# A change to a kernel

A Trainium2 kernel in raw Bass. Each change is traced through the code before it is run; then its result is given, and at the end why.

## The inputs

From the reference program:

~~~python
D_MODEL = 1024
BATCH = 1
SEQ = 256
DEPTH = 1
HEAD_DIM = 64
MOBA_HEADS = 8
DSA_HEADS = 8
N_HEADS = MOBA_HEADS + DSA_HEADS
MIX_WIDTH = N_HEADS * HEAD_DIM
MOBA_WIDTH = MOBA_HEADS * HEAD_DIM
DSA_WIDTH = DSA_HEADS * HEAD_DIM
MOBA_BLOCK = 256
MOBA_TOPK = 3
IDX_HEADS = 4
IDX_DIM = 64
DSA_TOPK_MAX = 256
N_BUCKETS = 32
MAX_DISTANCE = 4096
PEER_HEADS = 8
PEER_NKEYS = 128
PEER_EXPERTS = PEER_NKEYS * PEER_NKEYS
PEER_DKEY = 256
PEER_TOPK = 16
Q_CHUNK = 128
T_CHUNK = 128
EPS = 1e-6
PROJ_SIZES = (MOBA_WIDTH, MOBA_WIDTH, MOBA_WIDTH, DSA_WIDTH, DSA_WIDTH, DSA_WIDTH,
              IDX_HEADS * IDX_DIM, IDX_DIM, IDX_HEADS)
PROJ_WIDTH = 3 * MOBA_WIDTH + 3 * DSA_WIDTH + IDX_HEADS * IDX_DIM + IDX_DIM + IDX_HEADS
DEPTH_2 = 2
N_MIXERS = 2
ROPE_THETA = 10000.0
NORM_EPS = 1e-6
Q_BLOCK = 128
NSA_Q_HEADS = D_MODEL // HEAD_DIM
NSA_KV_HEADS = 4
NSA_GROUP = NSA_Q_HEADS // NSA_KV_HEADS
CMP_BLOCK = 32
CMP_STRIDE = 16
CMP_HIDDEN = 4 * HEAD_DIM
SEL_BLOCK = 64
def setup_inputs(seed=0):
    out = dict(first_inputs(seed))
    for name, value in second_inputs(seed + 1).items():
        if name != "x":
            out[name + "_2"] = value
    return out
def setup_inputs(seed=0):
    import zlib
    import numpy as np
    out = dict(_drawn_inputs(seed))
    spreads = {}
    factors = {'norm_attn': 7.068,
     'norm_ffn': 6.368,
     'norm_final': 7.559,
     'nsa_phi_b1_2': 44.17,
     'nsa_phi_b2_2': 41.144,
     'swa_sinks_2': 12.721,
     'ada_b_2': 3.611,
     'norm_g_2': 2.931,
     'nsa_cmp_pe_2': 4.271}
    for name, (base, spread) in spreads.items():
        noise = np.random.default_rng([zlib.crc32(name.encode()), seed]).standard_normal(out[name].shape)
        drawn = base * np.exp(spread * noise) if base else spread * noise
        out[name] = __import__('jax').numpy.asarray(drawn.astype(out[name].dtype))
    for name, factor in factors.items():
        out[name] = (out[name] * factor).astype(out[name].dtype)
    return out
~~~

## The kernel

This version passes the check below. Parts that the changes do not touch are left out, as marked.

~~~python
from contextlib import ExitStack
import numpy as np
import concourse.bass as bass
from concourse import mybir
F32 = mybir.dt.float32
BF16 = mybir.dt.bfloat16
I32 = mybir.dt.int32
U32 = mybir.dt.uint32
ALU = mybir.AluOpType
ACT = mybir.ActivationFunctionType
AX = mybir.AxisListType.X
P = 128
D = 1024
DB = D // P
T = 256
# ... lines 16 to 20 left out
SLOTS = 8
PEER_HEADS, NKEYS, TOPK = 8, 128, 16
# ... lines 23 to 36 left out
FIRST_CHUNK = {}
CHUNKS = 0
# ... lines 39 to 41 left out
SH1, SC1, G1, SH2, SC2, G2 = range(6)
ADA_VECS = 18
ADA_CHUNKS = ADA_VECS * DB
# ... lines 45 to 89 left out
A_P = 14848
A_PT = 16896
A_REL = 18944
A_SCORE = 19968
A_WIK = 21504
A_E = 22048
A_TAB = 22816
A_R = 22832
# ... lines 98 to 103 stand in the diff
A_EQ = 24576
A_VALS = 24064
A_IDXF = 23808
A_SMALL = 22528
SMALL_BLOCK = A_SMALL // T
ROPES2 = ([(m, "r", 0) for m in (0, 1, *range(4, 12))] + [(m, "k", par) for m in range(12, 16) for par in range(2)])
# ... lines 110 to 138 left out
def two_blocks(nc, a):
    ctx = ExitStack()
    with ctx:
        def sb(name, shape, dt=F32):
            return ctx.enter_context(nc.sbuf_tensor(name, shape, dt))
# ... lines 144 to 147 left out
        S = Sem()
        arena = sb("arena", [P, NKEYS * T])
        ring = sb("ring", [P, SLOTS, D])
        ada_ring = sb("ada_ring", [P, 2, D])
        ada_acc = sb("ada_acc", [P, D])
        X = sb("X", [P, TT, D])
        HT = sb("HT", [P, DB, T])
# ... lines 155 to 161 left out
        csilu = sb("csilu", [P, 2, DB])
        ctmp = sb("ctmp", [P, 2, DB])
        ada_b = sb("ada_b", [P, ADA_VECS, DB])
        norms = sb("norms", [P, 10, DB])
        mod = sb("mod", [P, ADA_VECS, DB])
        scl = sb("scl", [P, 6, DB])
        gate = sb("gate", [P, 4, DB])
        iw = sb("iw", [P, 2, 4])
        negmax = sb("negmax", [P, 2, 4])
        sums = sb("sums", [P, 2, 4])
        rsum = sb("rsum", [P, 2, 4])
# ... lines 173 to 179 stand in the diff
        ident = const[:, C_IDENT:C_IDENT + P]
        ones = const[:, C_ONES:C_ONES + P]
        iota = const[:, C_IOTA:C_IOTA + P]
        iota16 = const[:, C_IOTA16:C_IOTA16 + 16]
        rot = const[:, C_ROT:C_ROT + P]
        flip = const[:, C_FLIP:C_FLIP + P]
        def A(first, *shape):
            n = int(np.prod(shape))
            v = arena[:, first:first + n]
            if len(shape) == 2:
                return v.rearrange("p (a b) -> p a b", a=shape[0])
            if len(shape) == 3:
                return v.rearrange("p (a b c) -> p a b c", a=shape[0], b=shape[1])
            if len(shape) == 4:
                return v.rearrange("p (a b c d) -> p a b c d", a=shape[0], b=shape[1], c=shape[2])
            return v
        XN = A(A_XN, TT, D)
        QK = A(A_QK, 18, T)
        V1 = A(A_V, TT, D)
# ... lines 199 to 201 left out
        PR = A(A_P, 2, 4, T)
        PT = A(A_PT, 2, 4, 2, P)
        REL = A(A_REL, 4, T)
        SCORE = A(A_SCORE, 2, T)
        WIK = A(A_WIK, DB, 68)
# ... lines 207 to 212 stand in the diff
        COS, SIN = A(A_COS, T), A(A_SIN, T)
        Q2 = A(A_Q, DB, T)
        RAW = A(A_RAW, 3, T)
        KD = A(A_KD, 8, T)
        KC, VC = A(A_KC, 2, T), A(A_VC, 2, T)
# ... lines 218 to 227 left out
        def plan(kinds, unit0, step0):
            steps, unit = [], unit0
            for g in range(4):
                for t in range(TT):
                    ks = kinds(g)
                    for n, kind in enumerate(ks):
                        steps.append(dict(kind=kind, unit=unit, t=t, g=g, n=step0 + len(steps),
                                          first=n == 0, last=n == len(ks) - 1))
                    unit += 1
            return steps
# ... lines 238 to 240 left out
        def width(s):
            return N_CMP if s["kind"] == "cmp" else P * (s["t"] + 1)
        chunk = FIRST_CHUNK
        OUTS = {}
        n_out = 0
        for name, n in [("qk1", 18), ("out1", 8), ("wq", 16), ("u", NKEYS), ("nsa", 16), ("out2", 8),
# ... lines 247 to 252 left out
        block = ctx.enter_context(nc.Block())
        @block.sync
        def _(sp):
            sp.dma_start(cvec[:], a["cvec"]).then_inc(S["c_loaded"], 16)
            sp.dma_start(X[:], a["x"].rearrange("a (t p) d -> p (a t) d", p=P)).then_inc(S["x_loaded"], 16)
            sp.dma_start(const[:], a["const"][:, 0:C_CMP]).then_inc(S["const_loaded"], 16)
            for dst, src in [(ada_b[:], a["ada_b"]), (norms[:], a["norms"])]:
                sp.dma_start(dst, src).then_inc(S["vecs_loaded"], 16)
            sp.dma_start(valid[:], a["const"][:, C_VALID:C_VALID + 4]).then_inc(S["vecs_loaded"], 16)
# ... lines 262 to 292 stand in the diff
                pe.wait_ge(S[f"slot{c % SLOTS}"], more + 16 * (c // SLOTS + 1))
            def chunk_blocks(c, out, rhs, start=True, stop=True, more=0):
                arrived(c, more)
                w = ring[:, c % SLOTS, :]
                for k in range(DB):
                    m = pe.matmul(out, w[:, k * P:(k + 1) * P], rhs(k), start=start and k == 0,
                                  stop=stop and k == DB - 1)
                m.then_inc(S["chunk_used"], 1)
            def out_bank(n, more=None):
                if more is None:
                    if n >= 2:
                        pe.wait_ge(S["out_taken"], n - 1)
                else:
                    pe.wait_ge(S["out_taken"], more + (n - 1))
                return banks[:, 6 + n % 2, 0:T]
            def product(name, n, rhs, chunks_each=1, at=0, out0=0, between=lambda m: None):
                for m in range(n):
                    out = out_bank(OUTS[name] + out0 + m)
                    for q in range(chunks_each):
                        chunk_blocks(chunk[name] + at + m * chunks_each + q, out,
                                     lambda k: rhs(q * DB + k), q == 0, q == chunks_each - 1)
                    between(m)
            def h_rhs(k):
                return HT[:, k, :]
# ... lines 317 to 326 left out
            def ada_columns(v, acc, more=None):
                if more is None:
                    pe.wait_ge(S["ada_used"], ada_done(v))
                    if v:
                        pe.wait_ge(S["mod_ready"], v)
                else:
                    pe.wait_ge(S["ada_used"], more * DB + ada_done(v))
                    pe.wait_ge(S["mod_ready"], more + v)
                for b in range(DB):
                    m = pe.matmul(banks[:, 5, b:b + 1], acc[:, b * P:(b + 1) * P], ones[:, 0:1],
                                  start=True, stop=True)
                m.then_inc(S["ada_summed"], 1)
            def deep(name, chunks, cols, per=1):
                for c in range(chunks):
# ... lines 341 to 349 left out
                    m.then_inc(S["chunk_used"], 1)
            def scores(s, keys, queries):
                n, t, g, kind = s["n"], s["t"], s["g"], s["kind"]
# ... lines 353 to 355 left out
                for j in range(4):
# ... lines 357 to 364 left out
                    if kind in ("sel", "win"):
                        m = pe.matmul(o, ident_b[:], mask_b[:, 0, T - w:T], start=False, stop=True)
                    if kind == "swa":
                        m = pe.matmul(o, ident_b[:], mask_b[:, 1, T - w:T], start=False, stop=True)
                    if kind == "cmp":
# ... lines 370 to 383 left out
            def values(s, vals):
                n, t, g, w, u = s["n"], s["t"], s["g"], width(s), s["unit"]
                pe.wait_ge(S["pt_by_act"], n + 1)
                pe.wait_ge(S["pt_by_dve"], n + 1)
                if s["first"] and u >= 2:
                    pe.wait_ge(S["att_taken"], u - 1)
                kts = -(-w // P)
                for j in range(4):
                    for kt in range(kts):
                        ww = min(P, w - kt * P)
                        m = pe.matmul(banks[half[j % 2], 6 + u % 2, (j // 2) * P:(j // 2 + 1) * P],
                                      vals(s, 4 * g + j, kt)[0:ww], PT[0:ww, n % 2, j, kt, :],
                                      start=s["first"] and j < 2 and kt == 0, stop=s["last"] and kt == kts - 1,
                                      skip_group_check=True)
                m.then_inc(S["values_done"], 1)
            def attention(steps, keys, queries, vals):
                scores(steps[0], keys, queries)
                for i, s in enumerate(steps):
# ... lines 402 to 408 stand in the diff
                        m = pe.transpose(banks[:, 2 * t + b // 4, (b % 4) * P:(b % 4 + 1) * P],
                                         HT[:, b, tile[t]], ident)
                    m.then_inc(S["y_back"], 1)
                if block2:
                    for t in range(TT):
# ... lines 414 to 421 left out
            ada_columns(0, ACC1[:, 0, :])
            ada_columns(1, ACC1[:, 1, :])
# ... lines 424 to 426 left out
            for t in range(TT):
                for k in range(DB):
                    m = pe.matmul(banks[:, 4, t * P:t * P + 68], HT[:, k, tile[t]], WIK[:, k, :],
                                  start=k == 0, stop=k == DB - 1)
            m.then_inc(S["ik_ready"], 1)
            product("qk1", 18, h_rhs)
# ... lines 433 to 446 left out
            deep("v1", 8, D)
            pe.wait_ge(S["v1_taken"], 2)
            for v in range(2, 6):
                ada_columns(v, ACC1[:, v, :])
            pe.wait_ge(S["mod_ready"], 6)
# ... lines 452 to 462 left out
            product("wq", 16, h_rhs)
            pe.wait_ge(S["out_taken"], OUTS["wq"] + 16)
            for t in range(TT):
                for hp in range(16):
                    if t == 0 and hp % 8 == 0:
                        arrived(chunk["subkeys"] + hp // 8)
                    if t == 1 and hp % 4 == 0:
                        pe.wait_ge(S["sk_taken"], hp // 4 + 1)
                    m = pe.matmul(banks[:, hp // 4, (hp % 4) * P:(hp % 4 + 1) * P], QP[:, hp, tile[t]],
                                  ring[:, (chunk["subkeys"] + hp // 8) % SLOTS, (hp % 8) * P:(hp % 8 + 1) * P],
                                  start=True, stop=True)
                    if t == 1 and hp % 8 == 7:
                        m.then_inc(S["chunk_used"], 1)
# ... lines 476 to 495 stand in the diff
                gates(s, s, True)
            with pe.Fori(1, T // 8) as r:
                for s in range(2):
                    gates(s, r * 2 + s)
            pe.wait_ge(S["gates_used"], T // 4)
            v0 = chunk["v"]
            def experts(c, j, first, last, more=0):
                arrived(c, more)
                for b in range(DB):
                    m = pe.matmul(banks[:, b // 2, (b % 2) * T:(b % 2 + 1) * T], ring[:, c % SLOTS, b * P:(b + 1) * P],
                                  j, start=first and b % 2 == 0, stop=last, skip_group_check=True)
# ... lines 507 to 516 stand in the diff
            back_transpose(1, False)
            def rope(units, u0, raw0, more):
                for i, (raw, kind, par) in enumerate(units):
                    u = u0 + i
                    pe.wait_ge(S["out_taken"], raw0 + raw + 1)
                    if u >= 4:
                        pe.wait_ge(S["rope_done"], u - 3)
                    x = RAW[:, raw % 3, :]
                    if kind == "k":
# ... lines 526 to 532 left out
            def roped_product(name, n, units, u0, at=0):
# ... lines 534 to 536 left out
                def between(m):
                    for i, u in by.get(m - 1, []):
                        rope([u], u0 + i, OUTS[name], 0)
                product(name, n, h_rhs, between=between)
                for m in (n - 1,):
                    for i, u in by.get(m, []):
                        rope([u], u0 + i, OUTS[name], 0)
            def mlp(name, norm):
                norm_transpose(norm)
                c0, o0 = chunk["up" + name], OUTS["up" + name]
                with pe.Fori(0, 4) as r:
                    for s in range(SLOTS):
                        out = out_bank(o0 + s, r * SLOTS)
                        chunk_blocks(c0 + s, out, h_rhs, more=r * 16)
                pe.wait_ge(S["hidden_ready"], 32 * (int(name) - 1))
                c0, o0 = chunk["down" + name], OUTS["down" + name]
                with pe.Fori(0, 4) as r:
                    for i in range(2):
                        out = out_bank(o0 + i, r * 2)
                        for q in range(4):
                            chunk_blocks(c0 + 4 * i + q, out, lambda k: HIDDEN[:, q * DB + k, :], q == 0, q == 3,
                                         more=r * 16)
# ... lines 559 to 570 left out
            for kv in range(2):
# ... lines 572 to 577 left out
                for q in range(4):
# ... lines 579 to 589 left out
                    m.then_inc(S["chunk_used"], 1)
# ... lines 591 to 630 left out
            m.then_inc(S["chunk_used"], 1)
# ... lines 632 to 642 left out
        def _(act):
            def square_sums(n, tiles=range(TT)):
# ... lines 645 to 648 left out
                act.activation(small[:, 16 + 2 * n:18 + 2 * n], small[:, 2 * n:2 * n + 2], ACT.Sqrt, scale=1.0 / D,
                               bias=epsc[:]).then_inc(S["rms_ready"], 1)
            def norm(n, k):
# ... lines 652 to 654 left out
                layer, kind = divmod(n, 2)
                act.wait_ge(S["scl_ready"], n + 1)
                for b in (0, 1, 4, 5):
                    act.wait_ge(S["xt_ready"], DB // 2 * n + b // 2 + 1)
                    v = 6 * layer + (SH2 if kind else SH1)
                    act.activation(HT[:, b, :], banks[:, b // 2, (b % 2) * T:(b % 2 + 1) * T], ACT.Identity,
                                   scale=scl[:, n, b:b + 1], bias=mod[:, v, b:b + 1]).then_inc(S["ht_by_act"], 1)
            def take(name, n, dst, func=ACT.Copy, scale=lambda m: 1.0, each=1):
                for m in range(n):
                    act.wait_ge(S["chunk_used"], chunk[name] + each * (m + 1))
                    o = OUTS[name] + m
                    act.activation(dst(m), banks[:, 6 + o % 2, 0:T], func, scale=scale(m)).then_inc(S["out_taken"], 1)
            def exps(s):
# ... lines 668 to 671 left out
                for j in range(4):
                    m = act.activation(PR[:, n % 2, j, 0:w], banks[:, 2 * (n % 2) + j % 2, (j // 2) * T:(j // 2) * T + w],
                                       ACT.Exp, bias=negmax[:, n % 2, j:j + 1], accum_out=sums[:, n % 2, j:j + 1])
                if s["kind"] == "swa":
# ... lines 676 to 687 left out
            def take_values(s, Y):
                n, u = s["n"], s["unit"]
                act.wait_ge(S["values_done"], n + 1)
                act.activation(Y[:, 2 * s["g"]:2 * s["g"] + 2, tile[s["t"]]],
                               banks[:, 6 + u % 2, 0:T].rearrange("p (j c) -> p j c", j=2), ACT.Copy)\
                    .then_inc(S["att_taken"], 1)
            def attention(steps, Y):
                exps(steps[0])
                for i, s in enumerate(steps):
# ... lines 697 to 704 stand in the diff
            act.wait_ge(S["x_loaded"], 16)
            act.wait_ge(S["eps_ready"], 1)
            norm(0, 0)
            act.wait_ge(S["rows_taken"], 1)
            act.dma_start(bias_rows.ap(), A(A_R, ROW_COLS)[0:16, :]).then_inc(S["rows_stored"], 16)
# ... lines 710 to 714 left out
            act.activation(small[:, 42:44], small[:, 40:42], ACT.Sqrt, scale=1.0 / 64, bias=epsc[:]).then_inc(S["ik_rms"], 1)
            act.wait_ge(S["rows_stored"], 16)
            shifted = bass.AP(tensor=bias_rows, offset=0, ap=[[1, P], [ROW_COLS, 16], [1, T]])
            act.dma_start(BIAS, shifted).then_inc(S["bias_loaded"], 16)
            take("qk1", 18, lambda m: QK[:, m, :], scale=lambda m: 0.125 if m < 4 or 8 <= m < 12 else 1.0)
# ... lines 720 to 723 left out
            act.activation(rel[:, :, :, 0:P], banks[:, 0:2, :].rearrange("p a (h c) -> p h a c", h=2)[:, :, :, 0:P], ACT.Relu)\
# ... lines 725 to 727 left out
            act.activation(rel, banks[:, 2:4, :].rearrange("p a (h c) -> p h a c", h=2), ACT.Relu)\
                .then_inc(S["index_taken"], 1)
            act.wait_ge(S["chunk_used"], chunk["v1"] + 8)
# ... lines 731 to 735 left out
            take("out1", 8, lambda m: HT[:, m, :], ACT.Identity, lambda m: mod[:, G1, m:m + 1])
            norm(1, 1)
            take("wq", 16, lambda m: QP[:, m, :])
            for t in range(TT):
                for q in range(4):
                    if t and q % 2:
                        act.wait_ge(S["chunk_used"], chunk["subkeys"] + q // 2 + 1)
# ... lines 743 to 746 left out
            def experts(first, last):
                c0, o0 = chunk["u"], OUTS["u"]
                with act.Fori(first, last) as r:
                    for s in range(SLOTS):
                        act.wait_ge(S["chunk_used"], r * SLOTS + (c0 + s + 1))
                        act.activation(GA[:, bass.ds(r * SLOTS + s, 1), :].rearrange("p o t -> p (o t)"),
                                       banks[:, 6 + (o0 + s) % 2, 0:T], ACT.Gelu).then_inc(S["out_taken"], 1)
            rounds = [0, 3, 5, SMALL_BLOCK // SLOTS]
            for t in range(TT):
                experts(rounds[t], rounds[t + 1])
                act.wait_ge(S["top_shifted"], t + 1)
                top = A(A_SMALL + 512 + t * P, P)
                act.activation(top, top, ACT.Exp).then_inc(S["top_exp"], 1)
# ... lines 760 to 765 stand in the diff
                               scale=mod[:, G2, b:b + 1]).then_inc(S["peer_taken"], 1)
            act.wait_ge(S["y_back"], 2 * TT)
            act.dma_start(A(A_POS, T).bitcast(I32), a["pos"].to_broadcast([P, T])).then_inc(S["pos_loaded"], 16)
            act.dma_start(A(A_NF, D), a["norm_final"].to_broadcast([P, D])).then_inc(S["nf_loaded"], 16)
            act.dma_start(WG, a["wg"]).then_inc(S["wg_loaded"], 16)
            act.dma_start(A(A_SINK, 16), a["sinks"].to_broadcast([P, 16])).then_inc(S["sink_loaded"], 16)
            for dst, src in [(A(A_W2, 2, 2, HD), a["w2"]), (A(A_W2D, 2, 2, HD)[:, :, 0, :], a["w2"][:, 0, :, :]),
                             (A(A_W2D, 2, 2, HD)[:, :, 1, :], a["w2"][:, 0, :, :]), (A(A_PE, 2, 16), a["pe"]),
                             (A(A_B1, 4), a["b1"]), (A(A_B2K, 1), a["b2k"]), (A(A_B2V, HD)[0:1, :], a["b2v"])]:
                act.dma_start(dst, src).then_inc(S["phi_loaded"], 16)
# ... lines 776 to 780 left out
            act.wait_ge(S["branch_gate_ready"], 4)
            norm(2, 3)
            last_unit = {}
            for i, (raw, kind, par) in enumerate(ROPES2):
                last_unit[raw] = i
            for m in range(16):
                act.wait_ge(S["chunk_used"], chunk["nsa"] + m + 1)
                o = OUTS["nsa"] + m
                if m in (2, 3):
                    dst, scale = VC[:, m - 2, :], 1.0
                else:
                    dst, scale = RAW[:, m % 3, :], 0.125 if 4 <= m < 12 else 1.0
                    if m >= 3 and m - 3 in last_unit:
                        act.wait_ge(S["rope_done"], last_unit[m - 3] + 1)
                act.activation(dst, banks[:, 6 + o % 2, 0:T], ACT.Copy, scale=scale).then_inc(S["out_taken"], 1)
                if m == 5:
                    act.wait_ge(S["rope_done"], 2)
                    for kv, src in ((0, KC), (1, VC)):
                        if kv:
                            act.wait_ge(S["out_taken"], OUTS["nsa"] + 4)
                        for par in range(2):
                            for shift in range(2):
                                act.dma_start(Z[half[shift], kv, par::2, 0:T - 1], src[half[par], :, shift:shift + T - 1])\
# ... lines 804 to 807 left out
            act.wait_ge(S["chunk_used"], chunk["nsa_v"] + 4)
            for t in range(TT):
                act.activation(VV[:, t, :], banks[:, t, :], ACT.Copy).then_inc(S["vv_taken"], 1)
            for kv in range(2):
                act.wait_ge(S["pe_taken"], kv + 1)
                for mm in range(2):
                    act.activation(HID[:, 2 * kv + mm, :], banks[:, 2 + mm, 0:60], ACT.Gelu_apprx_tanh,
                                   bias=small[:, 48 + 2 * kv + mm:49 + 2 * kv + mm]).then_inc(S["hid_ready"], 1)
            act.wait_ge(S["cmp_ready"], 1)
            act.activation(A(A_KCC, 60), banks[:, 4, 0:60], ACT.Identity, bias=A(A_B2K, 1)).then_inc(S["cmp_taken"], 1)
            act.activation(A(A_VCC, T)[0:N_CMP, :], banks[0:N_CMP, 5, 0:T], ACT.Copy).then_inc(S["cmp_taken"], 1)
            attention(att2, Y2)
            def branch_out(name, k, each):
                for m in range(DB):
                    act.wait_ge(S["chunk_used"], chunk[name] + each * (m + 1))
# ... lines 823 to 829 left out
            def hidden(name):
                c0, o0, base = chunk["up" + name], OUTS["up" + name], 32 * (int(name) - 2)
                def take_relu(s, n, first=False):
                    act.wait_ge(S["chunk_used"], n + (c0 + s + 1))
                    if not first:
                        act.wait_ge(S["hidden_ready"], n + (base + s - 1))
                    act.activation(RELU[:, s, :], banks[:, 6 + (o0 + s) % 2, 0:T], ACT.Relu).then_inc(S["out_taken"], 1)
                for s in range(2):
                    take_relu(s, 0, True)
                with act.Fori(1, 16) as r:
# ... lines 840 to 847 left out
            for i, (raw, kind, par) in enumerate(ROPES3):
                last_unit[raw] = ROPE2 + i
            for m in range(9):
                act.wait_ge(S["chunk_used"], chunk["swa"] + m + 1)
# ... lines 852 to 854 left out
                act.activation(RAW[:, m % 3, :], banks[:, 6 + o % 2, 0:T], ACT.Copy, scale=0.125 if m else 1.0)\
                    .then_inc(S["out_taken"], 1)
            act.wait_ge(S["chunk_used"], chunk["swa"] + 10)
# ... lines 858 to 864 left out
        @block.vector
        def _(dve):
            links = [0]
            def link(ins):
                links[0] += 1
                ins.then_inc(S["dve_link"], 1)
                dve.wait_ge(S["dve_link"], links[0])
            def ada(v, acc, layer, more=None):
# ... lines 873 to 885 stand in the diff
                        m = dve.tensor_scalar(acc, w, x, None, ALU.mult)
                    m.then_inc(S["ada_used"], 1)
            def mod_column(v):
                dve.wait_ge(S["ada_summed"], v + 1)
                dve.tensor_tensor(mod[:, v, :], banks[:, 5, 0:DB], ada_b[:, v, :], ALU.add).then_inc(S["mod_ready"], 1)
            def scale_column(n, norm_row):
                layer, kind = divmod(n, 2)
                v = 6 * layer + (SC2 if kind else SC1)
                dve.scalar_tensor_tensor(out=scl[:, n, :], in0=mod[:, v, :], scalar=1.0, in1=norms[:, norm_row, :],
                                         op0=ALU.add, op1=ALU.mult).then_inc(S["scl_ready"], 1)
# ... lines 896 to 898 left out
            def norm(n, k):
                normalise(k)
                for t in range(TT):
                    dve.tensor_scalar(XN[:, t, :], X[:, t, :], small[:, 32 + t:33 + t], None, ALU.mult)\
                        .then_inc(S["xn_ready"], 1)
            def shift_banks(n):
                layer, kind = divmod(n, 2)
                v = 6 * layer + (SH2 if kind else SH1)
                dve.wait_ge(S["scl_ready"], n + 1)
                for b in (2, 3, 6, 7):
                    dve.wait_ge(S["xt_ready"], DB // 2 * n + b // 2 + 1)
                    dve.tensor_scalar(HT[:, b, :], banks[:, b // 2, (b % 2) * T:(b % 2 + 1) * T], scl[:, n, b:b + 1],
                                      mod[:, v, b:b + 1], ALU.mult, ALU.add).then_inc(S["ht_by_dve"], 1)
            def maxima(s):
                n, w = s["n"], width(s)
                dve.wait_ge(S["scores_ready"], n + 1)
                src = banks[:, 2 * (n % 2):2 * (n % 2) + 2, :].rearrange("p a (h c) -> p h a c", h=2)[:, :, :, 0:w]
                if s["kind"] != "swa":
                    dve.tensor_reduce(negmax[:, n % 2, :], src, AX, ALU.max, negate=True).then_inc(S["negmax_ready"], 1)
                    return
                sink = A(A_SINK, 16)[:, 4 * s["g"]:4 * s["g"] + 4]
                link(dve.tensor_reduce(dsink[:, n % 2, :], src, AX, ALU.max))
                link(dve.tensor_tensor(dsink[:, n % 2, :], dsink[:, n % 2, :], sink, ALU.max))
                link(dve.tensor_scalar(negmax[:, n % 2, :], dsink[:, n % 2, :], -1.0, None, ALU.mult))
                dve.tensor_tensor(dsink[:, n % 2, :], sink, dsink[:, n % 2, :], ALU.subtract).then_inc(S["negmax_ready"], 1)
            def scale_probs(s):
                n, w, kind = s["n"], width(s), s["kind"]
# ... lines 926 to 964 left out
            dve.wait_ge(S["mod_ready"], 2)
# ... lines 966 to 968 left out
            dve.tensor_tensor(A(A_R, ROW_COLS)[0:16, :], banks[0:16, 4, 0:ROW_COLS],
                              A(A_E, 2 * ROW_COLS)[0:16, ROW_COLS:2 * ROW_COLS], ALU.add).then_inc(S["rows_taken"], 1)
# ... lines 971 to 981 left out
            for t in range(TT):
                src = banks[:, 4, t * P:t * P + 64]
# ... lines 984 to 990 left out
            for t in range(TT):
# ... lines 992 to 1007 left out
                dve.tensor_scalar(sel_b[:, t, 0:w], sc, PICKED / 2, NEG, ALU.is_gt, ALU.mult).then_inc(S["sel_ready"], 1)
            for v in range(2, 6):
                mod_column(v)
            dve.wait_ge(S["mod_ready"], 6)
# ... lines 1012 to 1014 left out
            def residual1(k):
                for t in range(TT):
                    dve.wait_ge(S["y_back"], TT * k + t + 1)
                    y = banks[:, 2 * t:2 * t + 2, :].rearrange("p a b -> p (a b)")
                    dve.tensor_tensor(X[:, t, :], X[:, t, :], y, ALU.add).then_inc(S["x_ready"], 1)
# ... lines 1020 to 1022 left out
            vals, idxf = A(A_VALS, 16, 16), A(A_IDXF, 16, 16)
# ... lines 1024 to 1030 left out
            def top16(src, val, ind):
                link(dve.max(val[:, 0:8], src))
                dve.max_index(ind[:, 0:8], val[:, 0:8], src)
                link(dve.match_replace(src, val[:, 0:8], src, PICKED))
                link(dve.max(val[:, 8:16], src))
                return dve.max_index(ind[:, 8:16], val[:, 8:16], src)
            for t in range(TT):
                dve.wait_ge(S["sk_taken"], 4 * (t + 1))
                for hp in range(16):
                    m = top16(SK[:, t, hp, :], vals[:, hp, :], idx[:, hp, :])
                link(m)
                link(dve.tensor_copy(idxf, idx))
                hv = vals.rearrange("p (h two) k -> p h two k", two=2)
                hi = idxf.rearrange("p (h two) k -> p h two k", two=2)
                link(dve.tensor_tensor(cand, hv[:, :, 0, :].unsqueeze(3).to_broadcast([P, 8, 16, 16]),
                                       hv[:, :, 1, :].unsqueeze(2).to_broadcast([P, 8, 16, 16]), ALU.add))
# ... lines 1047 to 1052 left out
                for i, (op, k) in enumerate([(ALU.logical_shift_right, 4), (ALU.bitwise_and, 15)]):
# ... lines 1054 to 1056 left out
                    link(dve.tensor_tensor(eq, posf.unsqueeze(3).to_broadcast([P, 8, 16, 16]),
                                           iota16.unsqueeze(1).unsqueeze(1).to_broadcast([P, 8, 16, 16]), ALU.is_equal))
                    link(dve.tensor_tensor(eq, eq, hi[:, :, i, :].unsqueeze(2).to_broadcast([P, 8, 16, 16]), ALU.mult))
                    link(dve.tensor_reduce(picks[t][i], eq, AX, ALU.add))
                dve.wait_ge(S["top_exp"], t + 1)
                link(dve.tensor_reduce(small[:, 48:56], tops[t], AX, ALU.add))
                link(dve.reciprocal(small[:, 48:56], small[:, 48:56]))
                link(dve.tensor_tensor(tops[t], tops[t], small[:, 48:56].unsqueeze(2).to_broadcast([P, 8, 16]), ALU.mult))
            for i in range(3):
                for t in range(TT):
                    src = (tops[t] if i == 2 else picks[t][i]).rearrange("p a b -> p (a b)")
                    for r in range(4):
                        for c in range(4):
# ... lines 1070 to 1097 stand in the diff
                dve.tensor_tensor(g, g, banks[:, 4 + s, :].rearrange("p (t j) -> p j t", t=4), ALU.mult)\
                    .then_inc(S["gates_used"], 1)
            dve.wait_ge(S["pick_taken"], 3)
            dve.wait_ge(S["out_taken"], OUTS["u"] + NKEYS)
            onehots(0, 0)
            onehots(1, 1)
            with dve.Fori(0, T // 8 - 1) as r:
                for s in range(2):
                    apply_gates(s, r * 2 + s)
# ... lines 1107 to 1112 stand in the diff
            for t in range(TT):
                dve.scalar_tensor_tensor(out=X[:, t, :], in0=X[:, t, :], scalar=small[:, 32 + t:33 + t], in1=A(A_NF, D),
                                         op0=ALU.mult, op1=ALU.mult).then_inc(S["x_ready"], 1)
            c1 = 6.28125
            c2 = float(np.float32(np.float64(2 * np.pi - c1) // 2 ** -22 * 2 ** -22))
            c3 = float(2 * np.pi - c1 - c2)
# ... lines 1119 to 1122 left out
            link(dve.tensor_scalar(ang, ang, valid[:, 2:3], None, ALU.mult))
            for f in range(2):
                r = A(A_PHASE + 2 * T * f, T)
                link(dve.tensor_scalar(rnd, ang, float(1 / (2 * np.pi)), 0.25 * f, ALU.mult, ALU.add))
                link(dve.tensor_scalar(rnd, rnd, magic, None, ALU.add))
                link(dve.tensor_scalar(rnd, rnd, magic, None, ALU.subtract))
                link(dve.scalar_tensor_tensor(out=r, in0=rnd, scalar=-c1, in1=ang, op0=ALU.mult, op1=ALU.add))
                link(dve.scalar_tensor_tensor(out=r, in0=rnd, scalar=-c2, in1=r, op0=ALU.mult, op1=ALU.add))
                link(dve.scalar_tensor_tensor(out=r, in0=rnd, scalar=-c3, in1=r, op0=ALU.mult, op1=ALU.add))
                if f:
                    link(dve.tensor_scalar(r, r, float(np.pi / 2), None, ALU.add))
                dve.tensor_scalar(r, r, 3.1415925, -3.1415925, ALU.min, ALU.max).then_inc(S["phase_ready"], 1)
            def rope(units, u0, dst, only=None):
                for i, (raw, kind, par) in enumerate(units):
                    if only is not None and i not in only:
                        continue
                    u = u0 + i
                    dve.wait_ge(S["rotated"], u + 1)
                    t1, t2 = A(A_T1, T), A(A_T2, T)
                    x = banks[:, u % 4, 0:T] if kind == "k" else RAW[:, raw % 3, :]
                    if u:
                        dve.wait_ge(S["rope_done"], u)
                    dve.tensor_tensor(t1, x, COS, ALU.mult)
                    link(dve.tensor_tensor(t2, banks[:, u % 4, T:2 * T], SIN, ALU.mult))
                    dve.tensor_tensor(dst(i), t1, t2, ALU.add).then_inc(S["rope_done"], 1)
# ... lines 1148 to 1154 left out
            dve.tensor_scalar(GATE[:, 0, 0:48:3], GATE[:, 0, 0:48:3], valid[:, 0:1], None, ALU.mult).then_inc(S["gates2_ready"], 1)
            dve.wait_ge(S["phi_loaded"], 16 * 7)
            for kv in range(2):
                dve.wait_ge(S["chunk_used"], chunk["phi"] + 4 * (kv + 1))
                dve.tensor_tensor(small[:, 48 + 2 * kv:50 + 2 * kv], banks[:, 4:6, 0:1].rearrange("p a b -> p (a b)"),
                                  A(A_B1, 4)[:, 2 * kv:2 * kv + 2], ALU.add).then_inc(S["pe_taken"], 1)
            dve.wait_ge(S["gates2_ready"], 1)
            attention(att2)
            def residual2(k):
# ... lines 1164 to 1166 left out
                for t in range(TT):
                    dve.wait_ge(S["y_back"], TT * (2 + k) + t + 1)
                    y = banks[:, 2 * t:2 * t + 2, :].rearrange("p a b -> p (a b)")
                    dve.scalar_tensor_tensor(out=X[:, t, :], in0=y, scalar=small[:, 36 + 2 * (k % 2) + t:37 + 2 * (k % 2) + t],
                                             in1=X[:, t, :], op0=ALU.mult, op1=ALU.add).then_inc(S["x_ready"], 1)
            def hidden(name):
                o0, base = OUTS["up" + name], 32 * (int(name) - 2)
                with dve.Fori(0, 16) as r:
                    for s in range(2):
                        dve.wait_ge(S["out_taken"], r * 2 + (o0 + s + 1))
                        dve.tensor_tensor(HIDDEN[:, bass.ds(r * 2 + s, 1), :].rearrange("p o t -> p (o t)"), RELU[:, s, :],
                                          RELU[:, s, :], ALU.mult).then_inc(S["hidden_ready"], 1)
# ... lines 1179 to 1193 left out
def kernel(**inputs):
# ... lines 1195 to 1205 left out
    stream = np.concatenate([
# ... lines 1207 to 1224 left out
    ada = np.concatenate([m.reshape(DB, P, 6, D).transpose(2, 0, 1, 3).reshape(48, P, D)
# ... lines 1226 to 1249 left out
~~~

## The check

Each version is built for the chip and then run in the instruction-level simulator with its race detector on. The run must end, and the outputs must be finite and agree with the reference within bounds. A version can fail by a data race, a semaphore race, a deadlock, NaN or inf, wrong values, a read of memory that it has not written, or a refusal by the build. The simulator fills memory that was never written with NaN and refuses most reads of bytes that still belong to an earlier tile. The race detector takes semaphore waits and drains, with what follows from them, as order. Queue order serves between TensorE's matmuls and transposes, except in the row-tile case below; on another engine it does not order a compute instruction's write after an earlier compute instruction's read, whatever the distance. It also counts as data races, when nothing orders them, two engines on one PSUM bank and 32-partition quadrant, reads included; two matmuls from different row tiles of one tiling mode into one bank and quadrant; and two Pool instructions in which different Q7 cores both read or both write the same 16 partitions, the cores being counted from each operand's start partition. A wait on an engine's compute instruction covers its earlier compute instructions. Most reads of SBUF or PSUM bytes last written under another tensor's name are refused, padding included.

## Change 1, to the kernel above

~~~diff
--- before.py
+++ after.py
@@ -98,6 +98,7 @@
 A_IK = 23232
 A_IKT = 23488
 A_ACC = 24576
+ADA1_SLOTS = 4
 A_QP = 2048
 A_S = 28672
 A_CAND = 26624
@@ -173,7 +174,7 @@
         dsink = sb("dsink", [P, 2, 4])
         epsc = sb("epsc", [P, 1])
         valid = sb("valid", [P, 4])
-        onehot = HT[:, :, :].rearrange("p b t -> p (b t)").rearrange("p (s q h c) -> p s q h c", s=2, q=4, h=2)
+        onehot = HT[:, :, :].rearrange("p b t -> p (b t)").rearrange("p (s h q c) -> p s h q c", s=2, q=4, h=2)
         pickT = sb("pickT", [P, 3, T])
         banks = ctx.enter_context(nc.psum_tensor("banks", [P, 8, 512], F32))
         bias_rows = nc.dram_tensor("bias_rows", (16, ROW_COLS), F32, kind="Internal")
@@ -207,6 +208,7 @@
         IK = A(A_IK, TT, P)
         IKT = A(A_IKT, T)
         ACC1 = A(A_ACC, 6, D)
+        ada_ring1 = A(A_P, ADA1_SLOTS, D)
         QP = A(A_QP, 16, T)
         SK = A(A_S, TT, 16, P)
         GA = arena[:, :].rearrange("p (j t) -> p j t", j=NKEYS)
@@ -262,31 +264,46 @@
             sp.dma_start(A(A_E, 2 * ROW_COLS)[0:32, :], a["rows"]).then_inc(S["tab_loaded"], 16)
             sp.dma_start(A(A_TAB, 16)[0:32, :], a["tab"]).then_inc(S["tab_loaded"], 16)
             sp.dma_start(WIK, a["wik"]).then_inc(S["wik_loaded"], 16)
-            sp.wait_ge(S["ada_used"], DB)
+            def load_chunk(c, more=0):
+                s = c % SLOTS
+                sp.wait_ge(S["chunk_used"], more + (c - SLOTS + 1))
+                src = a["stream"][c] if isinstance(more, int) else a["stream"][bass.ds(more + c, 1)].rearrange("o p n -> (o p) n")
+                sp.dma_start(ring[:, s, :], src).then_inc(S[f"slot{s}"], 16)
+            def load_ada1(c):
+                if c >= ADA1_SLOTS:
+                    sp.wait_ge(S["ada_used"], c - ADA1_SLOTS + 1)
+                sp.dma_start(ada_ring1[:, c % ADA1_SLOTS, :], a["ada"][c]).then_inc(S[f"ada1_slot{c % ADA1_SLOTS}"], 16)
+            for c in range(2 * DB):
+                load_ada1(c)
             for c in range(SLOTS):
                 sp.dma_start(ring[:, c, :], a["stream"][c]).then_inc(S[f"slot{c}"], 16)
-            rounds = (CHUNKS - SLOTS) // SLOTS
+            for c in range(2 * DB, 6 * DB):
+                load_ada1(c)
+                if c % 2:
+                    load_chunk(SLOTS + (c - 2 * DB) // 2)
+            done = SLOTS + 2 * DB
+            before = -(-(chunk["v"] - done) // SLOTS)
+            with sp.Fori(0, before) as r:
+                for s in range(SLOTS):
+                    load_chunk(done + s, r * SLOTS)
+            done += before * SLOTS
+            with sp.Fori(0, ADA_VECS - 6) as r:
+                for s in range(SLOTS):
+                    load_chunk(done + s, r * SLOTS)
+                    sp.wait_ge(S["ada_used"], r * DB + (6 * DB + s - 1))
+                    sp.dma_start(ada_ring[:, s % 2, :], a["ada"][bass.ds(r * DB + (6 * DB + s), 1)].rearrange("o p n -> (o p) n"))\
+                        .then_inc(S[f"ada_slot{s % 2}"], 16)
+            done += (ADA_VECS - 6) * SLOTS
+            rounds = (CHUNKS - done) // SLOTS
             with sp.Fori(0, rounds) as r:
                 for s in range(SLOTS):
-                    sp.wait_ge(S["chunk_used"], r * SLOTS + (s + 1))
-                    sp.dma_start(ring[:, s, :], a["stream"][bass.ds(r * SLOTS + (SLOTS + s), 1)].rearrange("o p n -> (o p) n"))\
-                        .then_inc(S[f"slot{s}"], 16)
-            for c in range(SLOTS * (rounds + 1), CHUNKS):
-                sp.wait_ge(S["chunk_used"], c - SLOTS + 1)
-                sp.dma_start(ring[:, c % SLOTS, :], a["stream"][c]).then_inc(S[f"slot{c % SLOTS}"], 16)
+                    load_chunk(done + s, r * SLOTS)
+            for c in range(done + rounds * SLOTS, CHUNKS):
+                load_chunk(c)
             for t in range(TT):
                 sp.wait_ge(S["x_ready"], 7 * TT + t + 1 - TT)
                 sp.dma_start(a["out"][0, t * P:(t + 1) * P, :], X[:, t, :]).then_inc(S["stored"], 16)
             sp.wait_ge(S["stored"], 16 * TT)
-        @block.gpsimd
-        def _(pool):
-            for c in range(2):
-                pool.dma_start(ada_ring[:, c, :], a["ada"][c]).then_inc(S[f"ada_slot{c}"], 16)
-            with pool.Fori(0, ADA_CHUNKS // 2 - 1) as r:
-                for s in range(2):
-                    pool.wait_ge(S["ada_used"], r * 2 + (s + 1))
-                    pool.dma_start(ada_ring[:, s, :], a["ada"][bass.ds(r * 2 + (2 + s), 1)].rearrange("o p n -> (o p) n"))\
-                        .then_inc(S[f"ada_slot{s}"], 16)
         @block.tensor
         def _(pe):
             def arrived(c, more=0):
@@ -402,7 +419,9 @@
                     if i + 1 < len(steps):
                         scores(steps[i + 1], keys, queries)
                     probs_transpose(s)
-                    values(s, vals)
+                    if i:
+                        values(steps[i - 1], vals)
+                values(steps[-1], vals)
             def back_transpose(n, block2):
                 for t in range(TT):
                     for b in range(DB):
@@ -476,20 +495,17 @@
                     elif hp % 4 == 3:
                         m.then_inc(S["sk_ready"], 1)
             u0, o0 = chunk["u"], OUTS["u"]
-            plain = 4
-            for lo, hi in ((0, plain), (plain, NKEYS // SLOTS)):
-                with pe.Fori(lo, hi) as r:
-                    for s in range(SLOTS):
-                        out = out_bank(o0 + s, r * SLOTS)
-                        chunk_blocks(u0 + s, out, h_rhs, more=r * 16)
-                    if lo:
-                        ada_columns(6 - plain, ada_acc[:], more=r)
+            with pe.Fori(0, NKEYS // SLOTS) as r:
+                for s in range(SLOTS):
+                    out = out_bank(o0 + s, r * SLOTS)
+                    chunk_blocks(u0 + s, out, h_rhs, more=r * 16)
             def gates(s, group, first=False):
-                pe.wait_ge(S["onehot_ready"], group + 1)
+                pe.wait_ge(S["onehot1_ready"], group + 1)
+                pe.wait_ge(S["onehot2_ready"], group + 1)
                 if not first:
                     pe.wait_ge(S["gates_used"], group - 1)
                 for q in range(4):
-                    m = pe.matmul(banks[:, 4 + s, q * P:(q + 1) * P], onehot[:, s, q, 0, :], onehot[:, s, q, 1, :],
+                    m = pe.matmul(banks[:, 4 + s, q * P:(q + 1) * P], onehot[:, s, 0, q, :], onehot[:, s, 1, q, :],
                                   start=True, stop=True)
                 m.then_inc(S["gates_ready"], 1)
             for s in range(2):
@@ -507,10 +523,13 @@
                 m.then_inc(S["chunk_used"], 1)
             for j in range(SLOTS):
                 experts(v0 + j, GA[:, j, :], j == 0, False)
-            with pe.Fori(0, NKEYS // SLOTS - 2) as r:
-                for s in range(SLOTS):
-                    experts(v0 + SLOTS + s, GA[:, bass.ds(r * SLOTS + (SLOTS + s), 1), :].rearrange("p o t -> p (o t)"),
-                            False, False, r * 16)
+            for lo, hi in ((0, ADA_VECS - 6), (ADA_VECS - 6, NKEYS // SLOTS - 2)):
+                with pe.Fori(lo, hi) as r:
+                    for s in range(SLOTS):
+                        experts(v0 + SLOTS + s, GA[:, bass.ds(r * SLOTS + (SLOTS + s), 1), :].rearrange("p o t -> p (o t)"),
+                                False, False, r * 16)
+                    if lo == 0:
+                        ada_columns(6, ada_acc[:], more=r)
             for j in range(NKEYS - SLOTS, NKEYS):
                 experts(v0 + j, GA[:, j, :], False, j == NKEYS - 1)
             pe.wait_ge(S["peer_taken"], 8)
@@ -697,8 +716,9 @@
                     if i + 1 < len(steps):
                         exps(steps[i + 1])
                     take_probs(s)
-                    if s["last"]:
-                        take_values(s, Y)
+                    if i and steps[i - 1]["last"]:
+                        take_values(steps[i - 1], Y)
+                take_values(steps[-1], Y)
             act.dma_start(A(A_NF, 32)[:, 0:32], a["const"][:, C_CMP:C_CMP + 32]).then_inc(S["cmpm_loaded"], 16)
             act.wait_ge(S["c_loaded"], 16)
             act.activation(ctmp[:], cvec[:], ACT.Exp, scale=-1.0).then_inc(S["c_exp"], 1)
@@ -760,6 +780,20 @@
             experts(rounds[TT], rounds[TT + 1])
             act.wait_ge(S["pick_taken"], 3)
             experts(rounds[TT + 1], NKEYS // SLOTS)
+            def first_onehots(s, group, wait=True):
+                if wait:
+                    act.wait_ge(S["gates_ready"], group - 1)
+                for q in range(4):
+                    m = act.activation(onehot[:, s, 0, q, :], iota, ACT.Abs, scale=-1.0,
+                                       bias=pickT[:, 0, bass.ds(group * 4 + q, 1)])
+                m.then_inc(S["distances_ready"], 1)
+                act.wait_ge(S["distances_ready"], group + 1)
+                act.activation(onehot[:, s, 0], onehot[:, s, 0], ACT.Relu, scale=-1.0, bias=1.0)                    .then_inc(S["onehot1_ready"], 1)
+            for s in range(2):
+                first_onehots(s, s, False)
+            with act.Fori(1, T // 8) as r:
+                for s in range(2):
+                    first_onehots(s, r * 2 + s)
             act.wait_ge(S["chunk_used"], chunk["v"] + NKEYS)
             for b in range(DB):
                 act.activation(HT[:, b, :], banks[:, b // 2, (b % 2) * T:(b % 2 + 1) * T], ACT.Identity,
@@ -873,13 +907,16 @@
                 for k in range(DB):
                     c = v * DB + k
                     if more is None:
-                        dve.wait_ge(S[f"ada_slot{c % 2}"], 16 * (c // 2 + 1))
+                        slot = c % ADA1_SLOTS
+                        dve.wait_ge(S[f"ada1_slot{slot}"], 16 * (c // ADA1_SLOTS + 1))
                         if k:
                             dve.wait_ge(S["ada_used"], c)
+                        w = ada_ring1[:, slot, :]
                     else:
-                        dve.wait_ge(S[f"ada_slot{c % 2}"], more * (16 * DB // 2) + 16 * (c // 2 + 1))
+                        dve.wait_ge(S[f"ada_slot{k % 2}"], more * (16 * DB // 2) + 16 * (k // 2 + 1))
                         dve.wait_ge(S["ada_used"], more * DB + c)
-                    w, x = ada_ring[:, c % 2, :], csilu[:, layer, k:k + 1]
+                        w = ada_ring[:, k % 2, :]
+                    x = csilu[:, layer, k:k + 1]
                     if k:
                         m = dve.scalar_tensor_tensor(out=acc, in0=w, scalar=x, in1=acc, op0=ALU.mult, op1=ALU.add)
                     else:
@@ -1070,28 +1107,13 @@
                             m = dve.transpose(pickT[32 * c:32 * c + 32, i, t * P + 32 * r:t * P + 32 * r + 32],
                                               src[32 * r:32 * r + 32, 32 * c:32 * c + 32])
                 m.then_inc(S["pick_taken"], 1)
-            with dve.Fori(0, 12) as r:
-                dve.wait_ge(S["mod_ready"], r + 6)
-                ada(6, ada_acc[:], 1, r)
-                dve.wait_ge(S["ada_summed"], r + 7)
-                dve.tensor_tensor(mod[:, bass.ds(r + 6, 1), :].rearrange("p o b -> p (o b)"), banks[:, 5, 0:DB],
-                                  ada_b[:, bass.ds(r + 6, 1), :].rearrange("p o b -> p (o b)"), ALU.add)\
-                    .then_inc(S["mod_ready"], 1)
-            dve.wait_ge(S["mod_ready"], 18)
-            for n in range(2, 6):
-                layer, kind = divmod(n, 2)
-                scale_column(n, 2 + 4 * (layer - 1) + 2 * kind)
-                dve.scalar_tensor_tensor(out=gate[:, n - 2, :], in0=mod[:, 6 * layer + (G2 if kind else G1), :], scalar=1.0,
-                                         in1=norms[:, 3 + 4 * (layer - 1) + 2 * kind, :], op0=ALU.add, op1=ALU.mult)\
-                    .then_inc(S["branch_gate_ready"], 1)
             def onehots(s, group):
                 t = group * 4
                 for q in range(4):
                     c = bass.ds(t + q, 1)
-                    dve.tensor_scalar(onehot[:, s, q, 0, :], iota, pickT[:, 0, c], None, ALU.is_equal)
-                    m = dve.tensor_scalar(onehot[:, s, q, 1, :], iota, pickT[:, 1, c], pickT[:, 2, c],
+                    m = dve.tensor_scalar(onehot[:, s, 1, q, :], iota, pickT[:, 1, c], pickT[:, 2, c],
                                           ALU.is_equal, ALU.mult)
-                m.then_inc(S["onehot_ready"], 1)
+                m.then_inc(S["onehot2_ready"], 1)
             def apply_gates(s, group):
                 dve.wait_ge(S["gates_ready"], group + 1)
                 g = GA[:, :, bass.ds(group * 4, 4)]
@@ -1107,6 +1129,20 @@
                     onehots(s, r * 2 + (s + 2))
             for s in range(2):
                 apply_gates(s, T // 4 - 2 + s)
+            with dve.Fori(0, 12) as r:
+                dve.wait_ge(S["mod_ready"], r + 6)
+                ada(6, ada_acc[:], 1, r)
+                dve.wait_ge(S["ada_summed"], r + 7)
+                dve.tensor_tensor(mod[:, bass.ds(r + 6, 1), :].rearrange("p o b -> p (o b)"), banks[:, 5, 0:DB],
+                                  ada_b[:, bass.ds(r + 6, 1), :].rearrange("p o b -> p (o b)"), ALU.add)\
+                    .then_inc(S["mod_ready"], 1)
+            dve.wait_ge(S["mod_ready"], 18)
+            for n in range(2, 6):
+                layer, kind = divmod(n, 2)
+                scale_column(n, 2 + 4 * (layer - 1) + 2 * kind)
+                dve.scalar_tensor_tensor(out=gate[:, n - 2, :], in0=mod[:, 6 * layer + (G2 if kind else G1), :], scalar=1.0,
+                                         in1=norms[:, 3 + 4 * (layer - 1) + 2 * kind, :], op0=ALU.add, op1=ALU.mult)\
+                    .then_inc(S["branch_gate_ready"], 1)
             residual1(1)
             normalise(2)
             dve.wait_ge(S["nf_loaded"], 16)
~~~

### Trace

1. Hunks in order.
- ADA1_SLOTS = 4.
- `onehot` over HT becomes (s h q c).
- `ada_ring1` = arena from A_P, 4 x 1024 floats.
- SP: new `load_chunk`, `load_ada1`, and loops carrying both stream chunks and ada chunks; the gpsimd block goes. Semaphores slot*, ada1_slot*, ada_slot*, chunk_used, ada_used.
- PE attention: `values` one step late. PE u loop: `ada_columns` removed. PE `gates`: waits on onehot1_ready and onehot2_ready. PE v loop: split at 12, with `ada_columns(6, ada_acc[:], more=r)` in the first part (bank 5).
- ACT attention: `take_values` one step late. ACT `first_onehots` added.
- DVE `ada`: ring and waits changed. DVE `onehots`: second half only. DVE ada loop of 12: moved after the gates.

2. `ada_ring1` covers 14848 to 14848 + 4096 = 18944, exactly PR (14848, 2048 floats) and PT (16896, 2048 floats), and stops at A_REL. Is PR written while ada chunks still arrive? PE runs `pe.wait_ge(S["mod_ready"], 6)`, which needs all 48 early chunks consumed. Where the first `scores` stands is left out; the printed order of v1, `ada_columns` 2..5 and that wait suggests it follows. Nothing printed contradicts this.

3. First ada ring values. Chunk c waits ada_used >= c - 3, so op c - 4 is complete. c=4 waits 1; c=20 waits 17; c=47 waits 44. DVE waits `16 * (c // ADA1_SLOTS + 1)`: c=0 gives 16, c=4 gives 32, c=47 gives 192, matching 12 loads per slot. The next load on a slot is issued only after its previous reader finished. No data or semaphore race.

4. Interleave on SP: odd c from 17 loads stream chunk 8 + (c-16)//2, so c=17 loads 8 (chunk_used >= 1) and c=47 loads 23 (chunk_used >= 16). Chunk 10 comes after ada 21, which waits ada_used 18, so DVE must be inside `ada(2)` before PE can finish qk1. The position of the `ada(2..5)` calls on DVE is left out, so this stays open.

5. Attention. PE order is now scores(i+1), transpose(i), values(i-1). PT slot i%2 was read by values(i-2), issued on PE before transpose(i), so a wait on transpose(i) covers it. Banks 4 and 5 are the only ones left for transposes (scores 0-3, values 6-7). Formerly values(i-1) waited `pt_by_act` and `pt_by_dve` before transpose(i); now only a wait inside `probs_transpose`, left out, could hold it. Open. ACT drains unit u-2 after `take_probs` of a step whose transpose precedes PE's wait `att_taken >= u-1`; no cycle there.

6. One-hots on ACT. Abs(-iota + pick) gives the distance and Relu(1 - distance) gives 1 only at equality, exact for small integers. The Trainium skill's page "ScalarE: Activation LUTs" allows immediate scale and bias or [P,1] pointers. Relu waits distances_ready >= group+1, incremented by the last Abs. Groups 0 and 1 start after all u chunks were used, so HT is free. Group 2 waits gates_ready >= 1, group 33 waits 32, group 63 waits 62: each is two groups behind on the same s. PE's slices [s,0,q] and [s,1,q] match the writers. This closes.

7. Bank 5: `ada_columns` now runs after `pe.wait_ge(S["gates_used"], T // 4)`, so DVE has finished with gate banks 4 and 5, and the expert matmuls use banks 0-3. No bank conflict.

8. Late SP loop: the numbers. The stream before v is qk1 18, v1 8, out1 8, wq 16, subkeys 2 (`hp // 8`), u 128. In consumption order chunk["u"] = 52 and chunk["v"] = 180. `done` = 8 + 16 = 24; `before` = ceil(156/8) = 20; done becomes 184. Round r then loads stream chunk 184+8r+s (waits chunk_used >= 177+8r+s), then waits ada_used >= 8r+47+s, then loads ada chunk 48+8r+s.

9. First trips. Round 0: s=0 loads 184 and ada 48 (ada_used 47, met). s=1 loads 185 and ada 49 (48, met). s=2 loads 186, then waits ada_used 49: DVE must finish `apply_gates` first. That needs PE gates only, and u needs chunks up to 179, all loaded. DVE then runs ada(6), ops 48 to 55, while SP goes on. s=4 loads 188 after chunk_used 181, which PE's plain experts provide (180..187). ada_used reaches 56.

10. Can SP, PE and DVE all move past that?
- SP round 1: s=0 loads 192 (chunk_used 185), ada 56 (ada_used 55). s=1 loads 193 (186), ada 57 (ada_used 56). s=2 loads 194 (187), then waits ada_used >= 8+49 = 57.
- DVE: after op 55, iteration 0 executes `dve.wait_ge(S["ada_summed"], r + 7)`, that is 7. Only iteration 1's first op brings ada_used to 57, and it stands behind this wait.
- PE: ada_summed 7 comes from `ada_columns(6, ada_acc[:], more=r)` at r=0, placed after `experts(v0 + SLOTS + s, ...)` for s=0..7, chunks 188..195. Chunk 195 (195 % 8 = 3) waits slot3 for its load.
- SP loads 195 at round 1, s=3, after the ada wait at s=2.
The ring closes: SP waits for DVE, DVE for PE, PE for SP's chunk 195.

11. Does alignment rescue it? When SP blocks, chunks through done+10 are loaded, and PE needs v0+15. Escape needs done - v0 >= 5; here it is 184 - 180 = 4. One chunk is missing. The counts cross-check: `take("wq", 16`, `take("out1", 8`, `deep("v1", 8`, NKEYS = 128, qk1 18. The offset table itself is left out, but PE's sequential chunk_used accounting fixes it unless hidden lines consume further chunks.

12. Remaining places. Ada slot waits: more*64 + 16*(k//2+1), k=7 gives 64 at r=0 and 768 at r=11, matching 48 loads per slot. `ada_columns` waits mod_ready 6+r, consistent with DVE. Residual and scale columns still follow mod_ready 18.

13. Weighing: the cycle in step 10 holds on every schedule, given v0 = 180. The open bank 4/5 question in step 5 and DVE placement in step 4 rest on unseen lines; the latter would also end as a hang. Forecast: the run stops in the first round of the late ada columns, with PE waiting for chunk 195.

Verdict before the run: it deadlocks (chance of passing: 8 in 100).

### Result

The version deadlocked.

~~~text
DeadlockException: Deadlock detected!
simulate(): machine quiescent with 13 timeline(s) still parked — deadlock:
  Core 0: SP waits for DVE, DVE waits for PE, PE waits for SP.
  The program has branches, so an instruction said to be still to come may never run.
  Core 0: SP is stuck at I-7688 (FusedRegOps, just before kernel.py:294): ada_used (Sem110) is 56 and must be >= 57. DVE I-6727 (TensorScalarPtr, kernel.py:923) adds 1 on each pass of its loop, and DVE is stuck in that loop at I-7800; 7 more instructions would add to it.
  Core 0: DVE is stuck at I-7800 (FusedRegOps, just before kernel.py:1136): ada_su
~~~

## Trying a fix

Step 10 found it: SP's `ada_used` 56 against 57 is its wait at round 1, `s` = 2, and DVE's truncated wait, likely on `ada_summed`, needs `ada_columns` at `r` = 0. That call must precede chunk 195, so it moves behind `s == 1`.

~~~diff
--- before.py
+++ after.py
@@ -529,6 +529,6 @@
                         experts(v0 + SLOTS + s, GA[:, bass.ds(r * SLOTS + (SLOTS + s), 1), :].rearrange("p o t -> p (o t)"),
                                 False, False, r * 16)
-                    if lo == 0:
-                        ada_columns(6, ada_acc[:], more=r)
+                        if lo == 0 and s == 1:
+                            ada_columns(6, ada_acc[:], more=r)
             for j in range(NKEYS - SLOTS, NKEYS):
                 experts(v0 + j, GA[:, j, :], False, j == NKEYS - 1)
~~~

In round `r` PE now needs only chunk 189+8r before `ada_columns`, while SP stops at chunk 194+8r. SP's load of chunk 191+8r needs `chunk_used` 184+8r, already passed, so all eight ada chunks arrive. Twelve calls remain, and bank 5 stays apart from the experts' banks 0-3. The remaining risk is a race, perhaps in the delayed attention, that the deadlock hid; the printed late counts agree, so a pass is likely. Chance of passing: 85 in 100.

The patched version passed the check.

The pass confirms that the late loop completes once the columns follow `s == 1`; the patched version was not run on a chip. The patch cures the fault and keeps the change, but the experts from `s` = 2 on now stand behind the column's waits. "That call must precede chunk 195" holds for the printed SP order: one more `load_chunk` before the late loop, with `done` raised by one, would also serve by the counts.

## Why change 1 failed

The rule that decides comes from the code: on an in-order queue, a wait cannot be met by an increment that depends on work queued behind that wait. Before the change, the ada chunks had the gpsimd queue to themselves, and SP's stream loads, after a single early wait for `ada_used` at `DB`, waited on `chunk_used` alone, so no late ada wait stood in front of an expert chunk on SP's queue. A chip would hang too (not run): the Trainium skill's page "Debugging Trainium Hangs" lists unsatisfiable semaphore waits as a cause.

The trace in hindsight. Step 10 decided it, with the exact 57 against 56. Steps 8 and 11 took the chunk offsets from printed counts because the table is left out; the reported values and the pass fit them. The doubts in steps 4 and 5, on DVE placement and on banks 4 and 5 in attention, rested on left-out lines. The patched version keeps both arrangements, so under this check neither is a fault; the simulator pass does not settle the chip.

To carry over. When two load streams with different consumers are merged onto one in-order queue, compute for each blocking wait the last item already loaded in the other stream, and compare it with the last item the waited-for increment needs.
